# A change to a kernel

A Trainium2 kernel in Tile. Each change is traced through the code before it is run; then its result is given, and at the end why.

## The inputs

From the reference program:

~~~python
D_MODEL = 1024
BATCH = 1
SEQ = 512
DEPTH = 2
CHUNK = 64
N_MIXERS = 2
N_CONV_LAYERS = (DEPTH + 1) // 2
N_SSD_LAYERS = DEPTH // 2
N_MOD = 6
EPS = 1e-6
SC_WIDTH = 3
M_EXPAND = 2
M_D_INNER = M_EXPAND * D_MODEL
M_HEAD_DIM = 64
M_N_HEADS = M_D_INNER // M_HEAD_DIM
M_N_GROUPS = 8
M_HEADS_PER_GROUP = M_N_HEADS // M_N_GROUPS
M_D_STATE = 128
M_CONV_WIDTH = 4
M_CONV_DIM = M_D_INNER + 2 * M_N_GROUPS * M_D_STATE
M_IN_DIM = M_D_INNER + M_CONV_DIM + M_N_HEADS
SSD_CHUNK = CHUNK
D_FF = -(-8 * D_MODEL // (3 * 256)) * 256
DEPTH_2 = 1
HEAD_DIM = 64
A_HEADS = 8
A_KV_HEADS = 2
A_WINDOW = 128
B_HEADS = 8
B_KV_GROUPS = 2
CMP_BLOCK = 32
CMP_STRIDE = 16
CMP_HIDDEN = 256
SLC_BLOCK = 64
SLC_TOPK = 16
NSA_WINDOW = 512
NUM_BUCKETS = 32
MAX_DISTANCE = 128
D_FF_2 = 2816
CONV_WIDTH = 3
Q_BLOCK = 128
NEG = -1e30
BIG = 1e30
A_Q_DIM = A_HEADS * HEAD_DIM
A_KV_DIM = A_KV_HEADS * HEAD_DIM
B_Q_DIM = B_HEADS * HEAD_DIM
B_KV_DIM = B_KV_GROUPS * HEAD_DIM
def setup_inputs(seed=0):
    out = dict(first_inputs(seed))
    for name, value in second_inputs(seed + 1).items():
        if name != "x":
            out[name + "_2"] = value
    return out
def setup_inputs(seed=0):
    import zlib
    import numpy as np
    out = dict(_drawn_inputs(seed))
    spreads = {}
    factors = {'m_conv_b': 7.031,
     'm_d': 3.149,
     'm_norm_g': 8.0,
     'norm_mix_2': 8.0,
     'attn_sinks_2': 64.0,
     'cmp_pos_k_2': 8.0,
     'cmp_pos_v_2': 11.042,
     'norm_ffn_2': 4.268,
     'conv_b_2': 8.0}
    for name, (base, spread) in spreads.items():
        noise = np.random.default_rng([zlib.crc32(name.encode()), seed]).standard_normal(out[name].shape)
        drawn = base * np.exp(spread * noise) if base else spread * noise
        out[name] = __import__('jax').numpy.asarray(drawn.astype(out[name].dtype))
    for name, factor in factors.items():
        out[name] = (out[name] * factor).astype(out[name].dtype)
    return out
~~~

## The kernel

This version passes the check below. Parts that the changes do not touch are left out, as marked.

~~~python
import math
from contextlib import ExitStack
import numpy as np
import concourse.bass as bass
import concourse.tile as tile
from concourse import mybir
from concourse._compat import with_exitstack
from concourse.masks import make_identity
import concourse._compat as _compat
def _warn_once_fixed(msg, *args, **kwargs):
    pass
_compat.warn_once_per_call_stack = _warn_once_fixed
# ... lines 13 to 22 left out
OP = mybir.AluOpType
PSUM = bass.MemoryType.PSUM
EPS = 1e-6
D = 1024
T = 512
FF = 2816
KD = 8
KF = 22
def dram(ap, off, pat):
    return bass.AP(tensor=ap.tensor, offset=ap.offset + off, ap=pat)
class WeightStream:
# ... lines 34 to 42 left out
    def add_in(self, w, cols, kd=KD, group=128):
# ... lines 44 to 46 left out
        for c0, c in cols:
            loads.append(((slice(None), slice(o, o + c)), dram(w, c0, [[row, 128], [128 * row, kd], [1, c]])))
            o += c
        subs = [(slice(None), slice(j, min(j + group, n))) for j in range(0, n, group)]
        self.add(loads, [kd, n], subs)
    def add_out(self, w, half, k0, nk):
        row = w.shape[-1]
        src = dram(w, k0 * 128 * row + half * 512, [[row, 128], [128 * row, nk], [1, 512]])
        subs = [(slice(j, min(j + 2, nk)), slice(None)) for j in range(0, nk, 2)]
        self.add([((slice(None), slice(None)), src)], [nk, 512], subs)
    def _load(self, upto):
        while self.loaded < min(upto + 1, len(self.items)):
# ... lines 59 to 62 left out
            for (sa, sb), src in it["loads"]:
                self.nc.sync.dma_start(it["raw"][:, sa, sb], src)
            self.loaded += 1
    def _split(self, upto):
        while self.split < min(upto + 1, len(self.subs)):
# ... lines 68 to 71 left out
            h = self.pool.tile([128, 1024], F32R, name="wh", bufs=self.sb)
            l = self.pool.tile([128, 1024], F32R, name="wl", bufs=self.sb)
            h = h[:, :a * b].rearrange("p (a b) -> p a b", b=b)
            l = l[:, :a * b].rearrange("p (a b) -> p a b", b=b)
            self.nc.scalar.activation(h, raw, AF.Copy)
            self.nc.vector.tensor_tensor(l, raw, h.bitcast(F32), OP.subtract)
            self.subs[self.split] = (i, (h, l))
            last = self.split + 1 == len(self.subs) or self.subs[self.split + 1][0] != i
            self.split += 1
            if last:
                self._load(i + self.rb)
    def prefetch(self, n):
        self._split(self.used + n - 1)
    def get(self, ahead=None):
        k = self.used
        self.used += 1
        self._split(k + (self.sb - 1 if ahead is None else ahead))
        return self.subs[k][1]
@with_exitstack
def kernel_body(ctx: ExitStack, tc: tile.TileContext, I, out, stop=None):
    nc = tc.nc
    pe, act, dve, pool, sync = nc.tensor, nc.scalar, nc.vector, nc.gpsimd, nc.sync
    const = ctx.enter_context(tc.tile_pool(name="const", bufs=1))
    wpool = ctx.enter_context(tc.tile_pool(name="wpool", bufs=3))
    keep = ctx.enter_context(tc.tile_pool(name="keep", bufs=1))
    phase = {}
    dpool = ctx.enter_context(tc.tile_pool(name="dpool", bufs=1, space=bass.MemoryType.DRAM))
    ctx.enter_context(tc.manual_schedule())
    ws = WeightStream(nc, wpool, 2, 4)
    def ps(name="ps"):
        if name == "pf" and phase["attending"]:
            phase["ring"] ^= 1
            if phase["ring"]:
                name = "ps"
        return psum.tile([128, 512], F32, name=name, bufs={"ps": 5, "py": 2, "pf": 1}[name])
    def open_pool(key, name, **kw):
        st = ExitStack()
        phase[key] = (st, st.enter_context(tc.tile_pool(name=name, bufs=1, **kw)))
    def close_pool(key):
        phase.pop(key)[0].close()
    def work(shape, name, bufs=1, dt=F32):
        return phase["work"][1].tile(shape, dt, name=name, bufs=bufs)
    def hidden(dt=F32):
        return phase["hid"][1].tile([128, T], dt, name="hid", bufs=phase["nhid"])
    def tmp(name="t512", bufs=None, n=512, dt=F32):
        return work([128, n], name, bufs or phase.get("ntmp", 4), dt)
    def col(name="c1", bufs=8, n=1):
        return keep.tile([128, n], F32, name=name, bufs=bufs)
    psum = ctx.enter_context(tc.tile_pool(name="psum", bufs=1, space=PSUM))
# ... lines 121 to 126 stand in the diff
        def outw(w, nk):
            for half in range(2):
                for k in range(0, nk, 4):
                    ws.add_out(w, half, k, min(4, nk - k))
        for j in range(4):
            for g in (1, 2, 0):
                ws.add_in(I["a_w_in"], [(g * D + j * 256, 256)])
        outw(I["a_w_out"], 8)
        for j in range(0, KF // 2):
            ws.add_in(I["f_w_in"][0], [(j * 256, 256)])
            ws.add_in(I["f_w_in"][0], [(FF + j * 256, 256)])
        outw(I["f_w_out"][0], KF)
        ws.add_in(I["m_w_in"][0], [(6144, 32)])
        for g in range(8):
            ws.add_in(I["m_w_in"][0], [(2048 + 256 * g, 256)])
            ws.add_in(I["m_w_in"][0], [(4096 + 128 * g, 128), (5120 + 128 * g, 128)])
            ws.add_in(I["m_w_in"][0], [(256 * g, 256)])
        outw(I["m_w_out"][0], 16)
        for j in range(0, KF // 2):
            ws.add_in(I["f_w_in"][1], [(j * 256, 256)])
            ws.add_in(I["f_w_in"][1], [(FF + j * 256, 256)])
        outw(I["f_w_out"][1], KF)
        w2 = I["w_in_2"][0]
        def cmp_w1(w, i):
            ws.add([((slice(None), slice(None)), dram(w, i * 512 * 256, [[256, 128], [128 * 256, 4], [1, 256]]))],
                   [4, 256], [(slice(None), slice(None))])
# ... lines 153 to 159 stand in the diff
        for c0 in (2072, 1792, 2328, 1024):
            ws.add_in(w2, [(c0, 256)])
        for h in range(2):
            if h:
                for c0 in (2584, 2840):
                    ws.add_in(w2, [(c0, 256)])
            ws.add_in(I["w_up_a_2"][0], [(512 * h, 512)], kd=4, group=256)
        for c0 in range(3096, 4120, 256):
            ws.add_in(w2, [(c0, 256)])
        for h in range(2):
            ws.add_in(I["w_up_b_2"][0], [(512 * h, 512)], kd=4, group=256)
        outw(I["w_out_2"], 8)
        w2 = I["w_ffn_in_2"][0]
        for j in range(0, KF // 2):
            ws.add_in(w2, [(j * 256, 256)])
            ws.add_in(w2, [(FF + j * 256, 256)])
        outw(I["w_ffn_out_2"], KF)
    plan()
    def columns(src, rows, name, where=const):
        dst = where.tile([128, rows], F32, name=name)
        parts = []
        for r0 in range(0, rows, 128):
            n = min(128, rows - r0)
            t = work([128, 128], "tcol", 9)
            pool.dma_start(t[:n], dram(src, r0 * 128, [[128, n], [1, 128]]))
            parts.append((r0, n, t))
        def rest():
            for r0, n, t in parts:
                p = ps()
                pe.transpose(p[:, :n], t[:n], ident[:n, :n])
                dve.tensor_copy(dst[:, r0:r0 + n], p[:, :n])
        return dst, rest
    open_pool("early", "early", side="right")
    early = phase["early"][1]
    open_pool("ada", "ada")
    open_pool("work", "w0")
    c_col = const.tile([128, 8], F32, name="c_col")
# ... lines 197 to 207 left out
    def ada_tile(shape, name, bufs):
        return phase["ada" if "ada" in phase else "work"][1].tile(shape, F32, name=name, bufs=bufs)
# ... lines 210 to 228 left out
            ada_ps[n] = ps("pf")
# ... lines 230 to 251 left out
    def ada_end(n):
        (b, g), acc, p = ada_in.pop(n), ada_acc.pop(n), ps("py")
        for q in range(4):
            pe.matmul(p[32 * q:32 * q + 32, :256], ones[:, :32], acc[:, 256 * q:256 * q + 256], start=True, stop=True,
                      tile_position=(0, 32 * q))
        o = ada_tile([128, 512], "yg", 4)[:, :256]
        dve.scalar_tensor_tensor(o, p[:, :256], float(n % 3 == 1), b, op0=OP.add, op1=OP.add)
        if g is not None:
            dve.tensor_tensor(o, o, g, OP.mult)
        pool.dma_start(dram(mod[0:1, 0:1], n * D, [[256, 4], [1, 256]]), o[::32])
    class Ada:
        def __init__(self, rows):
            self.todo = [(n, s) for n in rows for s in range(8)]
            self.ready = []
            for _ in range(phase["nbig"]):
                self.load()
        def load(self):
            n = len(self.ready)
            if n < len(self.todo):
                self.ready.append(ada_load(*self.todo[n], pool))
        def step(self):
# ... lines 273 to 278 left out
            if self.todo:
                n, s = self.todo.pop(0)
                ada_step(n, s, self.ready.pop(0))
                self.load()
    def row(name, n):
        t = work([128, D], name)
        pool.dma_start(t, dram(mod[0:1, 0:1], n * D, [[0, 128], [1, D]]))
        return t
    def bcast(name, src, off, n=D):
        t = work([128, n], name)
        pool.dma_start(t, dram(src, off, [[0, 128], [1, n]]))
# ... lines 290 to 300 stand in the diff
    def rsqrt(v, n=1):
        y = col(f"r{n}", 4, n)
        pool.tensor_tensor(y, v, mhalf[:, :n], OP.pow)
        return y
    def mean_square(src, n, name="ms"):
        m = col(name, 6)
        junk = work([128, D + 1], "junk", 1, BF16)
        act.activation(junk[:, :n], src, AF.Square, scale=1.0 / 32.0, accum_out=m)
        return m
    class Split:
        def __init__(self):
            self.h = [keep.tile([128, 4, T], F32R, name=f"xh{i}") for i in range(2)]
            self.l = [keep.tile([128, 4, T], F32R, name=f"xl{i}") for i in range(2)]
            self.first = []
        def H(self, kt):
            return self.h[kt // 4][:, kt % 4, :]
        def L(self, kt):
            return self.l[kt // 4][:, kt % 4, :]
    hx = {}
    def scale_rows(b, r, A):
        h = hx[b] = ada_tile([128, D], "big", phase["nbig"])
        n = D // len(A)
        for i, a in enumerate(A):
            sl = slice(n * i, n * i + n)
            dve.scalar_tensor_tensor(h[:, sl], x[b][:, sl], r, a, op0=OP.mult, op1=OP.mult)
    def turn(b, B, X, tag):
        h = hx.pop(b)
        r = []
        for i in range(2):
            p = ps(tag)
            for k in range(4):
                kt = 4 * i + k
                pe.matmul(p[:, k * 128:(k + 1) * 128], h[:, kt * 128:(kt + 1) * 128], ident, is_transpose=True,
                          start=(k == 0), stop=(B is None and k == 3))
            if B is not None:
                B(p, i)
            p3 = p.rearrange("p (k t) -> p k t", k=4)
            act.activation(X.h[i][:, :, b * 128:(b + 1) * 128], p3, AF.Copy)
            r.append(p3)
        return r
    def low(b, r, X):
        sl = slice(b * 128, (b + 1) * 128)
        for i in range(2):
            dve.tensor_tensor(X.l[i][:, :, sl], r[i], X.h[i][:, :, sl].bitcast(F32), OP.subtract)
    def shift_rows(n):
# ... lines 346 to 348 left out
        for o in (0, 32):
            pool.dma_start(t[o:o + 4], dram(mod[0:1, 0:1], n * D, [[128, 4], [512, 2], [1, 128]]))
# ... lines 351 to 355 left out
    def gemm_in(X, w, p, n=128, nk=KD, o=0, k0=0, last=True):
        wh, wl = w
        for kt in range(k0, nk):
            a, b = wh[:, kt, o:o + n], wl[:, kt, o:o + n]
            pe.matmul(p[:n], a, X.H(kt), start=(kt == 0), stop=False)
# ... lines 361 to 374 stand in the diff
        def begin(self, upto):
            while len(self.w) < min(upto, len(self.ns)):
                i = len(self.w)
                self.w.append(ws.get(len(self.ns) - 1 - i))
                self.p.append(ps())
                gemm_half(self.X, self.w[i], self.p[i], self.ns[i], 0)
        def end(self):
            for i, n in enumerate(self.ns):
                gemm_half(self.X, self.w[i], self.p[i], n, 1)
                if i < len(self.ns) - 1:
                    ws.prefetch(i + 1)
            self.X.first = list(zip(self.p, self.ns))
    def gx(X, n=128, tag="ps"):
        if X.first:
            p, m = X.first.pop(0)
            assert m == n
            return p
        return gemm_in(X, ws.get(), ps(tag), n=n)
    TAIL = 6
    class OutHalf:
        def __init__(self, hid, nk, half, bufs=5):
            self.hid, self.nk, self.half, self.bufs = hid, nk, half, bufs
            self.banks = None
            self.tail = TAIL if half else 2
            self.taken = 0
            self.parts, self.W, self.k = {}, {}, 0
        def split(self, k):
            if k < self.nk and k not in self.parts:
                if self.half and k >= self.taken + 2:
# ... lines 404 to 408 left out
                act.activation(h, self.hid[k], AF.Copy)
                dve.tensor_tensor(l, self.hid[k], h.bitcast(F32), OP.subtract)
                self.parts[k] = (h, l)
        def mm(self, k, b):
            if self.banks is None:
                self.banks = [ps(t) for t in (("py", "py", "pf", "ps") if self.half else ("ps",) * 4)]
            h, l = self.parts[k]
            wh, wl = self.W[k]
            s = slice(b * 128, (b + 1) * 128)
            pe.matmul(self.banks[b], h[:, s], wh, start=(k == 0), stop=False)
            pe.matmul(self.banks[b], h[:, s], wl, start=False, stop=False)
            pe.matmul(self.banks[b], l[:, s], wh, start=False, stop=(k == self.nk - 1))
        def weights(self, k):
            if k % 2 == 0:
                w = ws.get(min(3, 3 - (k - self.nk + self.tail) // 2) if self.half else None)
                for j in range(2):
                    self.W[k + j] = (w[0][:, j, :], w[1][:, j, :])
        def early(self, upto, last=6):
            k = self.k
            while k < upto:
                self.split(k)
                if k + 1 < last:
# ... lines 431 to 436 left out
        def run(self, done, following=None):
            k0, nk, self.bufs = self.k, self.nk, 5
            for k in range(k0, nk):
                for j in range(4 if self.half else 3):
# ... lines 441 to 447 left out
                following.split(1)
            for b in range(4):
                for k in range(nk - self.tail, nk):
                    self.mm(k, b)
                done(b, self.banks[b])
# ... lines 453 to 463 stand in the diff
            pool.tensor_scalar(ss[b], m, EPS, None, op0=OP.add)
            yg[b] = ada_tile([128, 512], "yg", 4)
            dve.tensor_tensor(yg[b], bank, G[:, :512], OP.mult)
        def stats(b, bank):
            if gain is not None:
                t[b] = bank
                return
            m = mean_square(bank, 512)
            t[b] = tmp()
            dve.tensor_tensor(t[b], bank, G[:, 512:], OP.mult)
            v = col("v1", 4)
            pool.tensor_tensor(v, m, ss[b], OP.add)
            r1[b] = rsqrt(v)
        def update(b):
            lo, hi = x[b][:, :512], x[b][:, 512:D]
            if gain is None:
                dve.scalar_tensor_tensor(lo, yg[b], r1[b], lo, op0=OP.mult, op1=OP.add)
            dve.scalar_tensor_tensor(hi, t[b], gain if gain is not None else r1[b], hi, op0=OP.mult, op1=OP.add)
            if save:
                pool.dma_start(saved[b * 128:(b + 1) * 128, :], x[b][:, :D])
# ... lines 484 to 494 stand in the diff
            if b > 1:
                tp[b - 2] = turn(b - 2, B, X, "ps")
            if b:
                update(b - 1)
            if b > 1:
                low(b - 2, tp[b - 2], X)
            if b:
                scale_rows(b - 1, rsqrt(ms[b - 1]), [A])
            stats(b, bank)
            if b == 3:
                ws.prefetch(4)
                update(3)
                finish_first(X, F, B, tp, lambda: scale_rows(3, rsqrt(ms[3]), [A]))
# ... lines 508 to 511 left out
    def finish_first(X, F, B, tp, scale_last):
        if 1 not in tp:
            tp[1] = turn(1, B, X, "ps")
# ... lines 515 to 523 left out
    def conv(src, taps, bias):
        y = tmp()
        n = len(taps)
        act.activation(y, src, AF.Identity, bias=bias, scale=taps[-1])
        for d in range(1, n):
            dve.scalar_tensor_tensor(y[:, d:], src[:, :T - d], taps[n - 1 - d], y[:, d:], op0=OP.mult, op1=OP.add)
        return y
    def conv_swiglu(X):
        hid = []
        for j in range(0, KF, 2):
            us = []
            for i in range(2):
                p = gx(X)
                f = j + i
                us.append(conv(p, [cw2[:, 44 * k + f:44 * k + f + 1] for k in range(3)], cb2[:, f:f + 1]))
            if j == KF - 2:
                out = ready(hid, KF)
            for i in range(2):
                p = gx(X)
                f = KF + j + i
# ... lines 544 to 547 left out
                hid.append(h)
# ... lines 549 to 554 left out
    def swiglu(X, fill=None):
        hid = []
        for j in range(0, KF, 2):
            g = []
            for _ in range(2):
# ... lines 560 to 562 left out
                g.append(t)
            if fill and j:
                fill()
            if j == KF - 2:
                out = ready(hid, KF)
            for i, t in enumerate(g):
                p = gx(X)
                if fill and j:
                    fill()
                h = hidden()
                dve.tensor_tensor(h, t, p, OP.mult)
                hid.append(h)
        return hid, out
    def ssd(X):
        wp = phase["work"][1]
        G, R, P = 8, 4, 64
        upper = work([128, 128], "upper")
        pool.memset(upper, 1.0)
        pool.affine_select(upper, upper, pattern=[[1, 128]], compare_op=OP.is_ge, fill=0.0, base=0,
                           channel_multiplier=-1)
        brow = work([128, 32], "brow")
        arow = work([128, 32], "arow")
        drow = work([128, 32], "drow")
        pool.dma_start(brow, dram(I["m_dt_bias"], 0, [[0, 128], [1, 32]]))
        pool.dma_start(arow, dram(I["m_a_log"], 0, [[0, 128], [1, 32]]))
        pool.dma_start(drow, dram(I["m_d"], 0, [[0, 128], [1, 32]]))
        dcol = work([128, 16], "dcol")
        d2 = drow.rearrange("p (f e) -> p f e", e=2)
        for e in range(2):
            dve.tensor_copy(dcol[64 * e:64 * e + 64, :], d2[64 * e:64 * e + 64, :, e])
# ... lines 593 to 599 stand in the diff
        csd = dpool.tile([32, T], F32, name="csd")
        def b3(r):
            return r[:, None, :].to_broadcast(S)
        def r3(t):
            return t.rearrange("p (c h) -> p c h", c=4)
# ... lines 605 to 611 stand in the diff
            act.activation(arow, arow, AF.Exp)
            pool.tensor_scalar(arow, arow, -1.0, None, op0=OP.mult)
            dve.tensor_scalar(q, u, 2.0, None, op0=OP.add)
            dve.reciprocal(q, q)
            dve.tensor_tensor(s, u, q, OP.mult)
# ... lines 617 to 623 left out
        def sum_step():
            pc = ps()
# ... lines 626 to 632 left out
        def row_step():
            pt = ps()
            for c in range(4):
                pe.matmul(pt[:32, 128 * c:128 * c + 128], v[:, 32 * c:32 * c + 32], upper, start=True, stop=True)
            act.activation(csT[:32], pt[:32], AF.Copy)
# ... lines 638 to 642 left out
        def gemm(n):
            banks[n] = gx(X, tag={4: "py", 5: "pf"}.get(n % 6, "ps"))
        def pre(g, i):
            f = (2 * g, 2 * g + 1, 16 + g, 24 + g)[i]
            st.setdefault(g, {})[f"y{i}"] = conv(banks.pop(6 * g + i), [mconv[:, 32 * k + f:32 * k + f + 1] for k in range(4)],
# ... lines 648 to 653 left out
        def post(g, i):
# ... lines 655 to 671 left out
        def seg_exp(g):
            seg = st[g]["seg"]
            act.activation(seg, seg, AF.Exp)
        def ce_exp(g):
# ... lines 676 to 696 left out
        def turn_b(g):
# ... lines 698 to 703 left out
        def part2(g):
# ... lines 705 to 736 left out
        def part4(g, j):
            d = st[g]
            p = ps("py")
            for e in range(2):
                h = 2 * j + e
                for c in range(4):
                    o = p[64 * e:64 * e + 64, cut(c)]
                    pe.matmul(o, d["xdt"][:, c, 64 * h:64 * h + 64], d["seg"][:, h, cut(c)], start=True, stop=(c == 0),
                              tile_position=(0, 64 * e))
                    if c:
                        pe.matmul(o, d["S"][c][:, 64 * h:64 * h + 64], d["ce"][:, h, cut(c - 1)], start=False, stop=True,
                                  tile_position=(0, 64 * e))
# ... lines 749 to 757 left out
        def part5(g):
            d = st[g]
            p = ps("pf" if g == G - 1 else "ps")
# ... lines 761 to 765 left out
            dve.tensor_scalar(v, p[:, :4], EPS, None, op0=OP.add)
            d["r"] = rsqrt(v, 4)
        def part6(g):
            d = st.pop(g)
            p = ps("pf" if g == G - 1 else "ps")
            for c in range(4):
                pe.matmul(p[:, cut(c)], d["r"][:, c:c + 1].to_broadcast([128, 128]), ident, start=True, stop=True)
            for j in range(2):
# ... lines 774 to 776 left out
                hid.append(h)
        todo = {}
        def at(n, *fs):
            todo.setdefault(n, []).extend(fs)
        def do(f, *a):
            return lambda: f(*a)
        at(2, do(pre, 0, 0), do(pre, 0, 1), dt_step, do(fin, 0, 0), do(fin, 0, 1))
        at(4, row_step, sum_step, do(post, 0, 4), do(post, 0, 2))
        at(5, do(post, 0, 5), do(post, 0, 3), do(part2, 0), do(decays, 0))
        at(6, do(turn_b, 0), do(pre, 1, 0), do(seg_exp, 0), do(ce_exp, 0))
        at(7, do(part1, 0), do(part3, 0), do(fin, 1, 0), do(post, 1, 1))
        at(8, do(part4, 0, 0), do(part4, 0, 1))
        at(9, do(part5, 0))
        for g in range(1, G):
            n, end = 6 * g, g == G - 1
            if g > 1:
                at(n, do(post, g, 0))
                at(n + 1, do(post, g, 1))
            at(n + (1 if g > 1 else 2), do(decays, g))
            at(n + 2, do(post, g, 2))
            if end:
                at(n + 3, do(post, g, 3), do(part2, g), do(turn_b, g), do(seg_exp, g), do(ce_exp, g))
                at(n + 4, do(part3, g), do(part1, g))
            else:
                at(n + 3, do(pre, g, 3), do(seg_exp, g), do(ce_exp, g), do(fin, g, 3), do(part2, g))
                at(n + 4, do(turn_b, g))
                if g == 1:
                    at(10, do(part6, 0))
            at(n + 4, do(post, g, 4))
            at(n + 5, do(post, g, 5))
            if not end:
                at(n + 5, do(part3, g), do(part1, g))
            if not end:
                at(n + 7, do(part4, g, 0), do(part4, g, 1))
                at(n + 8, do(part5, g))
                at(n + 9, do(part6, g))
        out = OutHalf(hid, 2 * G, 0, 2)
        at(6 * G - 3, do(out.split, 0), do(out.split, 1))
        for n in range(6 * G):
            gemm(n)
            for f in todo.pop(n, []):
# ... lines 818 to 828 left out
    def bias_tables():
# ... lines 830 to 832 left out
        last = work([32, 8], "last")
        dve.memset(tab, -1e30)
        sync.dma_start(tab[:32], I["rel_bias_table_2"])
        sync.dma_start(last, dram(I["rel_bias_table_2"], 31 * 16 + 8, [[0, 32], [1, 8]]))
        pool.memset(cmp_bias[:, :, :15], 0.0)
        pool.memset(cmp_bias[:, :, 31:], -1e30)
        yield
# ... lines 840 to 862 left out
    def attention(X):
# ... lines 864 to 887 left out
        def q_stack(p, g):
            r = []
            a, b = halves(g)
            for e in range(2):
                r.append(att.tile([128, T], F32R, name="qs", bufs=8))
# ... lines 893 to 896 left out
        def k_stack(p, n):
            l = work([128, T], f"kl{n}", 1, F32R)
            r = []
            for g in range(2):
                h = work([128, T], f"kh{n}", 2, F32R)
                a, b = halves(g)
                act.activation(h[a], p[a], AF.Copy)
                act.activation(h[b], p[a], AF.Copy)
                r.append((h, l))
# ... lines 906 to 913 left out
        def v_copy(p):
            t = tmp()
            act.activation(t, p, AF.Copy)
            return t
        def v_stack(t, n):
            q = ps()
            for c in range(4):
                pe.transpose(q[:, 128 * c:128 * c + 128], t[:, 128 * c:128 * c + 128], ident)
            q4 = q.rearrange("p (c g e) -> p g c e", c=4, g=2)
            r = []
            for g in range(2):
                r.append(work([128, T], n, 2, F32R).rearrange("p (c e) -> p c e", c=4))
                act.activation(r[g][:, :, :64], q4[:, g], AF.Copy)
# ... lines 927 to 929 left out
        def gemm_steps(out, n=128, X=X, nk=KD, w=None, o=0, ahead=2):
            wh, wl = w or ws.get(2)
            p = ps("pf")
            for kt in range(nk):
                a, b = wh[:, kt, o:o + n], wl[:, kt, o:o + n]
                pe.matmul(p[:n], a, X.H(kt), start=(kt == 0), stop=False)
                pe.matmul(p[:n], a, X.L(kt), start=False, stop=False)
                pe.matmul(p[:n], b, X.H(kt), start=False, stop=(kt == nk - 1))
                if kt == ahead:
# ... lines 939 to 944 stand in the diff
                t = att.tile([128, T], F32, name="ga", bufs=8)
                u = att.tile([128, T], F32, name="ga", bufs=8)
                self.blk, self.u = t[:, :256], t[:, 256:]
                self.parts = [[v[:, :256], v[:, 256:]] for v in (u.bitcast(F32R), work([128, T], "cb", 2, F32R))]
            def prepare(self, s):
# ... lines 950 to 957 left out
            def divide(self, s):
                h, l = self.parts[s % 2]
                act.activation(h, self.blk, AF.Copy)
                dve.tensor_tensor(l, self.blk, h.bitcast(F32), OP.subtract)
            def stage(self, s):
                wh, wl = ws.get(2)
                if s == 0:
                    self.p = ps()
                p = self.p[:64, :256]
                h, l = self.parts[s % 2]
                for j in range(4):
                    c = slice(64 * j, 64 * j + 64)
                    pe.matmul(p, h[:, c], wh[:, j, :], start=(s == 0 and j == 0), stop=False)
                    pe.matmul(p, l[:, c], wh[:, j, :], start=False, stop=False)
                    pe.matmul(p, h[:, c], wl[:, j, :], start=False, stop=(s == 3 and j == 3))
# ... lines 973 to 977 left out
            def gelu(self, p):
                h, u = self.blk[:64], self.u[:64]
                act.activation(h, p, AF.Copy)
# ... lines 981 to 1017 left out
        class Split4:
# ... lines 1019 to 1026 left out
            def H(self, kt):
                return self.parts[kt][0]
            def L(self, kt):
                return self.parts[kt][1]
        class Parts:
            def __init__(self, pairs):
                self.pairs = pairs
            def H(self, kt):
                return self.pairs[kt // 2][0][:, kt % 2, :]
            def L(self, kt):
                return self.pairs[kt // 2][1][:, kt % 2, :]
        YB = Split4(yB)
        def fillers():
            b = []
            def wait(key, n):
                while done[key] < n:
                    yield "unit"
            cmp = []
            for key, pos in (("kc", pos_k), ("vc", pos_v)):
                yield from gemm_steps(b)
                p = b.pop()
                z = []
                for g in range(2):
                    t = att.tile([128, T], F32, name="ga", bufs=8)
                    a = halves(g)[0]
                    act.activation(t[:64], p[a], AF.Copy)
                    z.append(t)
# ... lines 1054 to 1059 left out
                cmp.append(c)
            def k_sel():
                yield from gemm_steps(b)
                val["ks"] = k_stack(b.pop(), 1)
            def v_sel():
                yield from gemm_steps(b, ahead=7)
# ... lines 1066 to 1081 stand in the diff
                r = []
                for _ in range(2):
                    yield from gemm_steps(b, ahead=7 if g == 0 else 2)
                    r += q_stack(b.pop(), g)
                val[f"qB{g}"] = r
            def products():
                yield from v_sel()
                yield from gate()
                yield from wait("S", 4)
                yield from queries(0)
            def gate_a(a):
                yield from gemm_steps(b)
                t = att.tile([128, T], F32, name="ga", bufs=8)
                act.activation(t, b.pop(), AF.Tanh, scale=0.5)
                a.append(t)
            yield from k_sel()
            rest = products()
            for c in cmp:
                for s in range(4):
                    if s > 1 and c is cmp[0]:
                        later(1, lambda: cmp[1].prepare(s - 2))
                    yield c.stage(s)
                    for _ in range(4):
                        while (r := next(rest)) == "unit":
                            yield r
                        yield
            yield from rest
            A = []
            for _ in range(2):
                yield from gate_a(A)
            yield from wait("S", 8)
            yield from gemm_steps(b)
            val["kw"] = k_stack(b.pop(), 0)
            yield from gemm_steps(b)
            t = v_copy(b.pop())
            later(7, lambda: val.__setitem__("vw", v_stack(t, "cb")))
            for _ in range(2):
                yield from gate_a(A)
            yield from queries(1)
            yield from wait("Y", 8)
            YA = Parts(yA)
            for h in range(2):
                if h:
                    A = []
# ... lines 1126 to 1134 left out
            for i in range(8):
# ... lines 1136 to 1140 left out
                if i == 4 or i == 5:
                    yield from wait("B", 4)
# ... lines 1143 to 1145 left out
                begun.append((w, ps("pf")))
# ... lines 1147 to 1167 left out
        class Unit:
# ... lines 1169 to 1250 left out
            def weights(self):
# ... lines 1252 to 1257 left out
                if kind != "a":
                    drain("gates")
                    dve.tensor_tensor(z, z, val["gates"][:, self.qb, "csw".index(kind), self.hs], OP.mult)
# ... lines 1261 to 1287 left out
                    Y[0] = ps("py")
# ... lines 1289 to 1295 left out
            def collect(self, Yb):
# ... lines 1297 to 1304 left out
                if self.kind == "a":
                    if qb == 0:
                        yA.append([att.tile([128, 2, T], F32R, name="ya", bufs=4) for _ in range(2)])
# ... lines 1308 to 1317 left out
        for _ in range(4):
# ... lines 1319 to 1325 left out
        due, tasks, first = {}, {}, 0
# ... lines 1327 to 1374 left out
        phase.update(attending=False)
# ... lines 1376 to 1388 left out
        for kt in range(2):
            gemm_in(YB, w, p, nk=kt + 1, o=128 * (i % 2), k0=kt, last=False)
            yield
    def merge(YB, ga, gb, begun):
        hid = []
        for k in range(8):
            if k > 3 and k % 2 == 0:
                w = ws.get(3 if k == 6 else 2)
            if k == 7:
                out = ready(hid, 8)
            if begun:
                w, p = begun.pop(0)
                gemm_in(YB, w, p, nk=4, o=128 * (k % 2), k0=2)
                if k == 1:
                    ws.prefetch(2)
            else:
                p = gemm_in(YB, w, ps(), nk=4, o=128 * (k % 2))
# ... lines 1406 to 1408 left out
            hid.append(h)
        return hid, out
    phase["nbig"] = 8
    params = [
# ... lines 1413 to 1421 left out
    aconv, mconv, mconvb, mnorm, cw2, cb2, pos_k, pos_v = (p[0] for p in params)
    bias_row = dpool.tile([16, 384], F32, name="bias_row")
    bias_rep = dpool.tile([128, 16, 384], F32, name="bias_rep")
    cmp_bias = const.tile([128, 8, 55], F32, name="cmp_bias")
    raws = {n: [] for n in range(2)}
    for k in range(3):
        raws[1].append(ada_load(1, k, sync))
    tables = bias_tables()
    next(tables)
    ada_begin(1, sync, dve)
# ... lines 1432 to 1459 stand in the diff
    dve.tensor_reduce(odd, ident[:64, :64].rearrange("p (a b) -> p a b", b=2)[:, :, 1], axis=mybir.AxisListType.X, op=OP.add)
    dve.tensor_scalar(sign, odd, -2.0, 1.0, op0=OP.mult, op1=OP.add)
    rows[0] = ada_first_end(0)
    parts, low0 = (ada_tile([128, 512], "yg", 4)[:64] for _ in range(2))
    dve.tensor_scalar(low0, rows[0], odd, None, op0=OP.mult)
    act.activation(parts.bitcast(F32R), rows[0], AF.Copy)
    dve.scalar_tensor_tensor(parts.bitcast(F32R), parts, sign, low0, op0=OP.mult, op1=OP.add)
    def B(p, i):
        q = slice(32 * i, 32 * i + 2)
        for k in range(4):
            c = slice(128 * k, 128 * k + 128)
            pe.matmul(p[:, c], parts[q, c].bitcast(F32R), one[q], start=False, stop=(k == 3))
    X = Split()
    F = First(X, [128] * 4)
    tp = {}
    for b in range(2):
# ... lines 1476 to 1482 stand in the diff
    phase["nhid"] = 8
    open_pool("hid", "h0")
    open_pool("work", "w1")
    hid = []
    def fill_a(k):
        for _ in range(3 if k in (2, 4, 6, 8) else 2):
            ada.step()
    for j in range(0, 8, 2):
        k = 3 * (j // 2)
        cs = []
        for _ in range(2):
            p = gx(X)
            t = tmp()
            act.activation(t, p, AF.Copy)
            cs.append(t)
        fill_a(k)
        ys = []
        for i in range(2):
# ... lines 1501 to 1504 left out
            ys.append(conv(u, [aconv[:, 8 * k + f:8 * k + f + 1] for k in range(3)], 0.0))
# ... lines 1506 to 1508 left out
        for i in range(2):
# ... lines 1510 to 1512 left out
            hid.append(h)
        fill_a(k + 2)
    X = sublayer_out(hid, 8, row("rowG", 2), row("rowA", 4), shift_rows(3), [128] * 4, begun=begun)
# ... lines 1516 to 1518 left out
    phase.update(nhid=KF, nbig=2)
# ... lines 1520 to 1523 left out
    X = sublayer_out(hid, KF, row("rowG", 5), row("rowA", 7), shift_rows(6), [32, 128, 128, 128], begun=begun)
    close_pool("work")
    close_pool("hid")
    phase["nhid"] = 16
    phase["nbig"] = 2
    open_pool("hid", "h1")
    open_pool("work", "w2")
    phase["ntmp"] = 3
    hid, begun = ssd(X)
    close_pool("work")
    phase["ntmp"] = 4
    open_pool("work", "w3")
    X = sublayer_out(hid, 16, row("rowG", 8), row("rowA", 10), shift_rows(9), [128] * 4, begun=begun)
    close_pool("work")
    close_pool("hid")
    phase["nhid"] = KF
# ... lines 1540 to 1542 left out
    X = sublayer_out(hid, KF, row("rowG", 11), bcast("rowA", I["norm_mix_2"], 0), None, [128] * 4, save=True, begun=begun)
# ... lines 1544 to 1547 left out
    phase["nhid"] = 8
    open_pool("att", "att")
    phase["ntmp"] = 2
# ... lines 1551 to 1553 left out
    open_x("x1", saved)
    phase["ntmp"] = 4
    open_pool("hid", "h3", side="right")
    open_pool("work", "w6")
    hid, begun = merge(*att)
    X = sublayer_out(hid, 8, None, bcast("rowA", I["norm_ffn_2"], 0), None, [128] * 4, gain=0.5, begun=begun)
# ... lines 1560 to 1566 stand in the diff
    sublayer_out(hid, KF, None, bcast("rowA", I["norm_final_2"], 0), None, gain=1.0, begun=begun)
    close_pool("work")
    close_pool("hid")
    close_pool("x")
_INS = ['x', 'c', 'ada_w', 'ada_b', 'norm_g', 'a_w_in', 'a_conv_w', 'a_w_out', 'm_w_in', 'm_conv_w', 'm_conv_b',
# ... lines 1572 to 1591 left out
def kernel(**inputs):
# ... lines 1593 to 1595 left out
    from concourse import mybir as _mybir
    from concourse.bass_utils import run_bass_kernel_spmd as _run
# ... lines 1598 to 1603 left out
    outs = [nc.dram_tensor(f"out_{i}_dram", s, _mybir.dt.from_np(_np.dtype(d)), kind="ExternalOutput").ap()
            for i, (s, d) in enumerate(_OUTS)]
# ... lines 1606 to 1609 left out
~~~

## The check

Each version is built for the chip and then run in the instruction-level simulator with its race detector on. The run must end, and the outputs must be finite and agree with the reference within bounds. A version can fail by a data race, a semaphore race, a deadlock, NaN or inf, wrong values, a read of memory that it has not written, or a refusal by the build. The simulator fills memory that was never written with NaN and refuses most reads of bytes that still belong to an earlier tile. Tile gives a tile its slot at its first write; tiles of one tag take their slots in the order in which the code first writes them, while other ready work may be reordered; a deadlock over slots is found when the kernel is built.

## Change 1, to the kernel above

~~~diff
--- before.py
+++ after.py
@@ -121,6 +121,8 @@
     phase.update(ring=0, attending=False)
     ident = const.tile([128, 128], F32, name="ident")
     make_identity(nc, ident)
+    strips = const.tile([128, 32], F32, name="strips")
+    nc.vector.tensor_reduce(strips, ident.rearrange("p (k h) -> p h k", k=4), axis=mybir.AxisListType.X, op=OP.add)
     ones = const.tile([128, 128], F32, name="ones")
     nc.gpsimd.memset(ones, 1.0)
     def plan():
@@ -153,7 +155,7 @@
         for c0, n in ((0, 256), (256, 256), (512, 256), (1280, 256), (1536, 128)):
             ws.add_in(w2, [(c0, n)])
         stages = iter([(w, i) for w in (I["cmp_w1_k_2"], I["cmp_w1_v_2"]) for i in range(4)])
-        for c0, n in ((1664, 128), (2048, 24), (768, 128), (896, 128)):
+        for c0, n in ((1664, 128), (2048, 32), (768, 128), (896, 128)):
             cmp_w1(*next(stages))
             ws.add_in(w2, [(c0, n)])
             cmp_w1(*next(stages))
@@ -290,11 +292,14 @@
         return t
     x = []
     saved = dpool.tile([T, D], F32, name="saved")
-    def open_x(name, src):
+    def open_x(name, src, blocks=range(4)):
         open_pool("x", name, side="right")
         x[:] = [phase["x"][1].tile([128, D + 1], F32, name=f"x{b}") for b in range(4)]
         for b in range(4):
             pool.memset(x[b][:, D:], 32.0 * math.sqrt(EPS))
+        load_x(src, blocks)
+    def load_x(src, blocks):
+        for b in blocks:
             sync.dma_start(x[b][:, :D], dram(src, b * 128 * D, [[D, 128], [1, D]]))
     mhalf = const.tile([128, 8], F32, name="mhalf")
     pool.memset(mhalf, -0.5)
@@ -361,14 +366,22 @@
             pe.matmul(p[:n], a, X.L(kt), start=False, stop=False)
             pe.matmul(p[:n], b, X.H(kt), start=False, stop=(last and kt == nk - 1))
         return p
+    def strip(kt, n):
+        if n > 32:
+            return slice(0, n), {}, kt == 0, kt == KD - 1
+        z = 32 * (kt % 4)
+        return slice(z, z + 32), {"tile_position": (0, z)}, kt < 4, kt >= KD - 4
     def gemm_half(X, w, p, n, half):
         wh, wl = w
         s = slice(256 * half, 256 * half + 256)
+        terms = [(wh, kt) for kt in range(KD)] + [(wl, kt) for kt in range(KD)] if n <= 32 else \
+            [(v, kt) for kt in range(KD) for v in (wh, wl)]
+        for v, kt in terms:
+            o, at, first, _ = strip(kt, n)
+            pe.matmul(p[o, s], v[:, kt, :n], X.H(kt)[:, s], start=first and v is wh, stop=False, **at)
         for kt in range(KD):
-            pe.matmul(p[:n, s], wh[:, kt, :n], X.H(kt)[:, s], start=(kt == 0), stop=False)
-            pe.matmul(p[:n, s], wl[:, kt, :n], X.H(kt)[:, s], start=False, stop=False)
-        for kt in range(KD):
-            pe.matmul(p[:n, s], wh[:, kt, :n], X.L(kt)[:, s], start=False, stop=(kt == KD - 1))
+            o, at, _, last = strip(kt, n)
+            pe.matmul(p[o, s], wh[:, kt, :n], X.L(kt)[:, s], start=False, stop=last, **at)
     class First:
         def __init__(self, X, ns):
             self.X, self.ns, self.w, self.p = X, ns, [], []
@@ -453,11 +466,20 @@
     def sublayer_out(hid, nk, G, A, B, first=None, gain=None, save=False, begun=None):
         yg, ss, t, r1, ms, tp = {}, {}, {}, {}, {}, {}
         X = Split() if first else None
+        if not first:
+            half = work([128, 1], "half")
+            pool.memset(half, 0.5)
         F = First(X, first) if first else None
         def half_done(b, bank):
             if gain is not None:
                 xb = x[b][:, :512]
                 dve.scalar_tensor_tensor(xb, bank, gain, xb, op0=OP.mult, op1=OP.add)
+                if not first:
+                    m = mean_square(xb, 512)
+                    pool.tensor_scalar(m, m, 1024.0, 1024.0 * EPS, op0=OP.mult, op1=OP.add)
+                    pool.tensor_tensor(x[b][:, D:], m, half, OP.pow)
+                    hx[b] = ada_tile([128, D], "big", phase["nbig"])
+                    dve.tensor_tensor(hx[b][:, :512], xb, A[:, :512], OP.mult)
                 return
             m = mean_square(bank, 512)
             ss[b] = col("ss", 4)
@@ -484,11 +506,13 @@
             ms[b] = mean_square(x[b], D + 1)
         def tail_done(b, bank):
             if not first:
-                stats(b, bank)
-                update(b)
-                h = ada_tile([128, D], "big", phase["nbig"])
-                dve.scalar_tensor_tensor(h, x[b][:, :D], rsqrt(ms[b]), A, op0=OP.mult, op1=OP.mult)
-                sync.dma_start(dram(out, b * 128 * D, [[D, 128], [1, D]]), h)
+                hi = x[b][:, 512:D]
+                dve.scalar_tensor_tensor(hi, bank, gain, hi, op0=OP.mult, op1=OP.add)
+                h, r = hx.pop(b), rsqrt(mean_square(x[b][:, 512:], 513))
+                act.activation(h[:, :512], h[:, :512], AF.Copy, scale=r)
+                dve.scalar_tensor_tensor(h[:, 512:], hi, r, A[:, 512:], op0=OP.mult, op1=OP.mult)
+                for i in range(2):
+                    sync.dma_start(dram(out, b * 128 * D + 512 * i, [[D, 128], [1, 512]]), h[:, 512 * i:512 * i + 512])
                 return
             if b == 3:
                 ws.prefetch(2)
@@ -593,7 +617,7 @@
         pool.dma_start(bias_rep, dram(bias_row[0:1, 0:1], 0, [[0, 128], [384, 16], [1, 384]]))
         p_dt = gx(X, 32)
         dtT = tmp()
-        act.activation(dtT[:32], p_dt[:32], AF.Copy)
+        act.activation(dtT, p_dt, AF.Copy)
         S = [128, 4, 32]
         v, u, s, s2, q, dt = (work([128, 128], n) for n in ("dv", "du", "dte", "ds", "dq", "dt"))
         cs, dte, dec, csT = u, s, s2, dtT
@@ -605,7 +629,7 @@
         def dt_step():
             p = ps()
             for c in range(4):
-                pe.transpose(p[:, 32 * c:32 * c + 32], dtT[:32, 128 * c:128 * c + 128], ident[:32, :32])
+                pe.matmul(p[:, 32 * c:32 * c + 32], dtT[:, 128 * c:128 * c + 128], strips, start=True, stop=True)
             dve.tensor_tensor(r3(v), r3(p[:, :128]), b3(brow), OP.add)
             dve.scalar_tensor_tensor(u, v, -1.0, v, op0=OP.mult, op1=OP.max)
             act.activation(u, u, AF.Exp, scale=-1.0)
@@ -939,6 +963,17 @@
                     ws.prefetch(3)
                 yield
             out.append(p)
+        def strip_steps(out):
+            wh, wl = ws.get(2)
+            p = ps("pf")
+            for i, (w, x) in enumerate(((wh, X.H), (wh, X.L), (wl, X.H))):
+                for k in range(0, KD, 4):
+                    for kt in range(k, k + 4):
+                        o, at, first, last = strip(kt, 32)
+                        pe.matmul(p[o], w[:, kt, :32], x(kt), start=(first and i == 0), stop=(last and i == 2), **at)
+                    yield
+            ws.prefetch(3)
+            out.append(p)
         class Compress:
             def __init__(self, z, pos, key):
                 self.z, self.pos, self.key = z, pos, key
@@ -1066,16 +1101,17 @@
                 t = v_copy(b.pop())
                 later(7, lambda: val.__setitem__("vs", v_stack(t, "v1")))
             def gate():
-                yield from gemm_steps(b, 24, ahead=7)
+                yield from strip_steps(b)
                 t = tmp()
-                act.activation(t[:24], b.pop()[:24], AF.Tanh, scale=0.5)
+                act.activation(t, b.pop(), AF.Copy)
                 def turned():
                     p = ps()
                     for c in range(4):
-                        pe.transpose(p[:, 24 * c:24 * c + 24], t[:24, 128 * c:128 * c + 128], ident[:24, :24])
+                        pe.matmul(p[:, 32 * c:32 * c + 32], t[:, 128 * c:128 * c + 128], strips, start=True, stop=True)
                     gates = work([128, 4, 3, 8], "gates")
-                    dve.tensor_scalar(gates, p[:, :96].rearrange("p (c h b) -> p c b h", c=4, h=8), 1.0, 0.5,
-                                      op0=OP.add, op1=OP.mult)
+                    act.activation(gates, p[:, :128].rearrange("p (c f) -> p c f", c=4)[:, :, :24]
+                                   .rearrange("p c (h b) -> p c b h", h=8), AF.Tanh, scale=0.5)
+                    dve.tensor_scalar(gates, gates, 1.0, 0.5, op0=OP.add, op1=OP.mult)
                     val["gates"] = gates
                 later(8, turned)
             def queries(g):
@@ -1432,28 +1468,31 @@
     ada_begin(0, sync, dve)
     for k in range(3, 8):
         raws[1].append(ada_load(1, k, sync))
-    open_x("x0", I["x"])
+    open_x("x0", I["x"], (0, 1))
     for k in range(8):
         raws[0].append(ada_load(0, k, sync, True))
     ws._load(0)
+    load_x(I["x"], (2, 3))
     rows = {}
     for n in (1, 0):
         for k in range(8):
             ada_first(n, k, raws[n][k])
+            if n == 0:
+                if k == 9:
+                    next(tables)
+                for p in params[:2] if k == 1 else params[2:4] if k == 1+1 else params[4:6] if k == 1+2 else params[6:] if k == 1+3 else []:
+                    p[1]()
         if n:
             next(tables)
             rows[1] = ada_first_end(1)
+            next(tables)
             A = []
             for q in range(2):
                 p = ps()
                 pe.matmul(p, ones[32 * q:32 * q + 1, :], rows[1][32 * q:32 * q + 1, :], start=True, stop=True)
                 A.append(p)
-            r0 = [rsqrt(mean_square(x[b], D + 1)) for b in range(4)]
             for b in range(2):
-                scale_rows(b, r0[b], A)
-            next(tables)
-            for p in params:
-                p[1]()
+                scale_rows(b, rsqrt(mean_square(x[b], D + 1)), A)
     one = work([64, 128], "one", 1, F32R)
     act.activation(one, ones[:64], AF.Copy)
     odd, sign = work([64, 1], "odd"), work([64, 1], "sign")
@@ -1476,7 +1515,7 @@
         tp[b] = turn(b, B, X, "py")
         low(b, tp[b], X)
         ws.prefetch(b + 1)
-        scale_rows(b + 2, r0[b + 2], A)
+        scale_rows(b + 2, rsqrt(mean_square(x[b + 2], D + 1)), A)
     finish_first(X, F, B, tp, lambda: None)
     ada = Ada((2, 3, 4))
     close_pool("work")
@@ -1560,7 +1599,7 @@
     close_pool("work")
     close_pool("att")
     close_pool("hid")
-    phase["nhid"] = KF
+    phase.update(nhid=KF, nbig=4)
     open_pool("hid", "h4")
     open_pool("work", "w7")
     hid, begun = conv_swiglu(X)
~~~

### Trace

1. The hunks in order.
- `strips` [128,32] in `const`, reduced from `ident`.
- Gate weight load widened from (2048,24) to (2048,32).
- `open_x` gains `blocks`; `load_x` is new.
- `strip`; `gemm_half` writes 32-partition strips when n ≤ 32.
- `half` [128,1] when `not first`.
- `half_done`, final call: partial square sum into `x[b][:, D:]`; `hx[b]`, tag "big".
- `tail_done`, final call: norm over 513 columns, two output DMAs.
- `dtT` copies 128 partitions.
- `dt_step`: matmul with `strips` replaces the transpose.
- `strip_steps`, with `ps("pf")`.
- `gate`: copy, matmul with `strips`, Tanh afterwards.
- Start-up: x blocks 2, 3 load later; `params` closures move into the n=0 loop; `next(tables)` moves; `r0` goes.
- `scale_rows(b + 2, ...)` forms its own rsqrt.
- `nbig=4` in the last phase.

2. `strips`. In `"p (k h) -> p h k", k=4` the column is 32k+h and the sum runs over k, so `strips[p,h]` is 1 where p mod 32 = h. VectorE writes it after `make_identity`, and Tile orders later TensorE reads. All 128×32 elements are written.

3. Do the strip groups in `gemm_half` disturb each other's written-bits? Only the `first` list `[32, 128, 128, 128]` reaches n=32. Half 0 writes columns 0..255. The terms (wh,0)..(wh,3) have `kt < 4` and `v is wh`, so they start at z=0,32,64,96. The Trainium skill, PSUM — Partial Sum Buffer, states that a first matmul clears the bank's bits only on the quadrants it writes, and that groups in different quadrants are independent. Terms (wh,4..7), all (wl,·) and the `X.L` terms then add, with stop on kt 4..7. Quadrant q holds the sum over kt=q and q+4, three products each.
Half 1 starts again and clears the bits of columns 0..255. Those sums are finished, the data stays, and no later matmul touches them. For n=128, `strip` gives `slice(0,128)`, no tile position, start at (wh,0), stop at kt=7, and the order wh,wl per kt: the earlier sequence.

4. Are the strip matmuls legal operands? `wh` and `X.H` are F32R tiles. The output `p[32:64, s]` begins at partition 32 with `tile_position=(0, 32)`, so the column tile equals the output's start partition, and the row tile is 0 for all four. The same page records that float32r matmuls force the column-group mask to 0xf. It also records that silicon cleared only the quadrants written. Every column-tiled matmul printed in the earlier version (`ada_end`) uses the F32 `ones`, and the dtypes in `part4` are left out. Whether the builder accepts a float32r matmul at column tile 32, 64 or 96, the Trainium skill does not say. This question stays open. By the written-quadrant rule the arithmetic is right.

5. `dtT` and `dt_step`. Both halves together write all 128 partitions × 512 columns of `p_dt`, so `act.activation(dtT, p_dt, AF.Copy)` reads written PSUM. For chunk c, the matmul gives out[t,h] = Σ_p dtT[p,128c+t]·strips[p,h], the four quadrant partials added and transposed. Four single-matmul groups write columns 0..31, 32..63, 64..95 and 96..127, each with start and stop. Later clears touch bits only. `csT` aliases `dtT` and is written in `row_step` at slot 4, after `dt_step` at slot 2; Tile orders that write behind the reads.

6. `strip_steps` and `gate`. Columns 2048..2079 lie inside `w_in_2`, which is read up to 4119. The extra 8 are finite weights of the next block. The `ws.get(2)` count is one, as in `gemm_steps`. Start falls on i=0, kt 0..3; stop falls on i=2, kt 4..7; all 128×512 elements are written. After the `strips` matmul, `[:, :, :24]` keeps f = 3h+b per chunk, matching the old `(c h b)` with h=8. Tanh at scale 0.5, then (t+1)·0.5, is unchanged. The PSUM input has three free dims.
Does the smaller yield count starve `next(rest)`? The loop takes 2×4×4 = 32 non-"unit" yields. `products` supplies 8 + 6 + 16 = 30. That is short, so a recount is needed against the earlier version: 8 + 8 + 16 = 32, exactly the 32 taken.

7. That count followed through. `v_sel` is one `gemm_steps` with nk=8: 8 yields. `strip_steps` yields once per (i,k): i in 0..2, k in {0,4}: 6 yields. `wait("S", 4)` yields only "unit", which `while (r := next(rest)) == "unit"` passes on without counting. `queries(0)` runs `gemm_steps` twice: 16 yields. The total is 30.
- cmp[0], s=0,1: calls 1..8, `v_sel`.
- cmp[0], s=2: calls 9..12, strip yields 1..4.
- cmp[0], s=3: calls 13, 14, strip yields 5, 6; calls 15, 16, queries yields 1, 2.
- cmp[1], s=0..2: calls 17..28, queries yields 3..14.
- cmp[1], s=3: calls 29, 30, queries yields 15, 16. Call 31 runs the last `q_stack`, sets `val["qB0"]`, and `products` returns.

`next(rest)` has no default, so call 31 raises StopIteration inside the generator `fillers`, which Python turns into a RuntimeError. In the earlier version call 32 took the last yield and `yield from rest` finished the tail. The driver of `fillers` is left out. A handler for StopIteration there would not catch RuntimeError, and `fillers` must run past this point to supply "kw" and `queries(1)`. The error arises while the kernel is being traced.

8. The shift also moves the `ws.get` order. `plan` queues per pair: stage, column block, stage. Before, the first queries `get` came at call 17, after cmp[1].stage(0). The plan order is k-stage0 first, which `k_sel` precedes in the code, so the mapping rests on omitted lines. Now that `get` comes at call 15, before cmp[1].stage(0), so two weight blocks would swap. Tracing reaches this swap before step 7's error, and a [4,256] stage block indexed at kt ≥ 4 in `gemm_steps` would itself be refused at build.

9. Final norm. With m = Σlo²/1024, `x[:,D]` = sqrt(Σlo² + 1024·EPS). The 513-column mean square is (Σhi² + Σlo² + 1024·EPS)/1024 = mean + EPS, which is correct. Four `hx` tiles live until `tail_done`, and `nbig=4` covers them.

10. Start-up. `k == 9` never occurs for k in 0..7. The `next(tables)` calls remain three in total. `params` slices [:2], [2:4], [4:6], [6:] run at k=1..4 and cover all eight. Blocks 2, 3 are loaded before `mean_square(x[b + 2], D + 1)`. Two "ps" banks in `A` stay held while the closures rotate through the other three.

11. Weighing. The values in steps 2, 3, 5 and 9 hold. Two yields fewer in `gate` break the interleaving in `fillers`: the weight order shifts at call 15 and `next(rest)` is exhausted at call 31. Both happen at trace time on every schedule. The float32r column tiling of step 4 is a further possible refusal. The forecast is that the build stops before any simulation.

Verdict before the run: the build refuses it (chance of passing: 4 in 100).

### Result

The version was refused by the build.

~~~text
AssertionError: matmul output free dimension mismatch: expected 128 (rhs free dimension), but got 256
  line 1199, in pump: while n > 0 and tick() not in ("unit", "end"):
  line 1190, in tick: r = next(fill, "end")
  line 1139, in fillers: yield c.stage(s)
  line 1005, in stage: pe.matmul(p, h[:, c], wh[:, j, :], start=(s == 0 and j == 0), stop=False)
~~~

## Trying a fix

Step 8 found it. `strip_steps` yields 6 times where `gemm_steps` yielded 8, so `queries(0)` takes its block before `cmp[1].stage(0)`. That stage then holds the `(768, 128)` block: rhs 128, output `p[:64, :256]` 256. A repair must supply eight yields, at their source.

~~~diff
--- before.py
+++ after.py
@@ -968,10 +968,12 @@
             p = ps("pf")
             for i, (w, x) in enumerate(((wh, X.H), (wh, X.L), (wl, X.H))):
-                for k in range(0, KD, 4):
-                    for kt in range(k, k + 4):
-                        o, at, first, last = strip(kt, 32)
-                        pe.matmul(p[o], w[:, kt, :32], x(kt), start=(first and i == 0), stop=(last and i == 2), **at)
-                    yield
-            ws.prefetch(3)
+                for kt in range(KD):
+                    o, at, first, last = strip(kt, 32)
+                    pe.matmul(p[o], w[:, kt, :32], x(kt), start=(first and i == 0), stop=(last and i == 2), **at)
+                    n = KD * i + kt + 1
+                    if n == 3 * KD:
+                        ws.prefetch(3)
+                    if n % 3 == 0:
+                        yield
             out.append(p)
         class Compress:
~~~

The 24 matmuls keep their order and now yield after every third: 8 yields, 32 with `v_sel` and `queries(0)`. Each `ws.get` returns to its planned place, and `prefetch(3)` again precedes the eighth yield. The trace already passed the float32r strips of `gemm_half`, which eases step 4. What remains are faults the early stop may have hidden: the space for `nbig=4` and `half` in the last phase, and slot order in the changed start-up. These weigh moderately. Chance of passing: 77 in 100.

The patched version was refused by the build.

~~~text
DOES NOT COMPILE: (Matmult: I-4727)Source Kernel "kernel:"File "kernel.py",line 381 [INTERNAL_ERROR] [NCC_IXCG864] ISA check failed
 6# 0x00005649829F659B in bin/walrus_driver
[cut]
~~~

### A second try, on top of the first

The first fault is gone: tracing ended, and the code generator now refuses what step 4 left open. The message is cut and names no operand, only `Matmult: I-4727` and line 381. Counted from the hunk header `+366,22`, line 381 is the first `pe.matmul` of `gemm_half`. For n=128 it is the earlier instruction; for n=32 the change gives its F32R operands `tile_position` (0, z). The PSUM page of the Trainium skill says float32r forces column group 0xf, which contradicts a column tile at 32, 64 or 96, so that pairing is the likely fault. `ada_end` column-tiles 32 outputs over 128 rows in F32 and builds. The repair tried here supplies F32 operands to every strip matmul, both loops of `gemm_half` and `strip_steps` alike. A bitcast keeps the strips; dropping the positions would undo them.

~~~diff
--- before.py
+++ after.py
@@ -372,4 +372,6 @@
         z = 32 * (kt % 4)
         return slice(z, z + 32), {"tile_position": (0, z)}, kt < 4, kt >= KD - 4
+    def plain(a, n):
+        return a.bitcast(F32) if n <= 32 else a
     def gemm_half(X, w, p, n, half):
         wh, wl = w
@@ -379,8 +381,8 @@
         for v, kt in terms:
             o, at, first, _ = strip(kt, n)
-            pe.matmul(p[o, s], v[:, kt, :n], X.H(kt)[:, s], start=first and v is wh, stop=False, **at)
+            pe.matmul(p[o, s], plain(v[:, kt, :n], n), plain(X.H(kt)[:, s], n), start=first and v is wh, stop=False, **at)
         for kt in range(KD):
             o, at, _, last = strip(kt, n)
-            pe.matmul(p[o, s], wh[:, kt, :n], X.L(kt)[:, s], start=False, stop=last, **at)
+            pe.matmul(p[o, s], plain(wh[:, kt, :n], n), plain(X.L(kt)[:, s], n), start=False, stop=last, **at)
     class First:
         def __init__(self, X, ns):
@@ -970,5 +972,6 @@
                 for kt in range(KD):
                     o, at, first, last = strip(kt, 32)
-                    pe.matmul(p[o], w[:, kt, :32], x(kt), start=(first and i == 0), stop=(last and i == 2), **at)
+                    pe.matmul(p[o], plain(w[:, kt, :32], 32), plain(x(kt), 32), start=(first and i == 0),
+                              stop=(last and i == 2), **at)
                     n = KD * i + kt + 1
                     if n == 3 * KD:
~~~

The strips now have the operand dtype, row count and column positions that `ada_end` already builds with. The stored words are the same, and F32 products are no coarser. Order, start and stop flags and the eight yields stay. The cut message leaves the dtype inferred, not proven. Accumulating F32 groups over column tiles is not printed elsewhere, though single ones are, and the simulator has yet to judge start-up and the final norm. Chance of passing: 77 in 100.

The patched version passed the check.

The run confirms that the eight yields and the F32 strips together pass; not run on a chip. The patch cures both refusals and keeps the strips, giving up float32r there. It does not show that `strip_steps` needed F32: the refusal placed at line 381 lies in `gemm_half`, and no run tested the second loop or `strip_steps` alone. The first try's "must supply eight yields" is stricter than the code: the first `get` of `queries(0)` must come after `cmp[1].stage(0)`, at call 17 or later, so `strip_steps` needs at least eight yields, and nine to eleven would keep the order of the `get` calls too.

## Why change 1 failed

The weight stream is a fixed queue: `plan` sets the order and each `ws.get` takes the next block, whoever asks. Each `get` inside `rest` must therefore fall between the two stages whose blocks surround its own in `plan`. The eight yields of `gemm_steps`, two stages' worth of `next(rest)` calls, kept that before the change; six do not.

After (1536,128), `plan` queues k0, (1664,128), k1, k2, (2048,32), k3, v0, (768,128), v1, v2, (896,128), v3. The early `ws.get(2)` of `queries(0)` took v0. Calls 15 and 16 traced only kt=0 and 1, which fit its [4,256] shape, so the refusal waited for the next stage.

The second fault appeared once tracing ended. A float32r matmul sets the full column group, by the Trainium skill's PSUM page, which does not fit a column tile at 32, 64 or 96; the patch gives the strips F32 operands. That the dtype caused the refusal is inferred, and the passing run, with F32 at the same positions, bears it out. Before the change, `gemm_half` passed no `tile_position` at any n.

On a chip. The build refuses this version, so no program exists and nothing reaches a chip.

The trace in hindsight. Step 8 decided the first refusal: the `get` at call 15 swaps two blocks, ahead of step 7's error. Its refusing line is wrong: "indexed at kt ≥ 4 in `gemm_steps`" is never reached, since kt=0 and 1 are all that is traced before `stage` is refused. Step 8's "the mapping rests on omitted lines" is also not so: the earlier version passes, so each of its stages took a [4,256] block, and the printed order of stages and products fits the queue only with k0 at `cmp[0].stage(0)`. Step 7's exhaustion at call 31 recounts correctly but was not run; the patched version has 32 yields. Step 11's "Both happen at trace time" is therefore false: the swap stops the trace after call 16, so call 31 is never made. Step 4's open question decided the second refusal: tracing accepted the float32r strips, code generation refused a matmul of `gemm_half`, and the patched version passes with F32 operands. Step 10's total of three `next(tables)` calls is correct.

To carry over. When a change alters the number of yields in a generator that is interleaved by a fixed `next()` count with other consumers of one ordered weight queue, replay the `get` calls against the planned order and compare each block's shape with its first use. When it adds column tiles, check the operand dtype too: passing the trace does not mean that code generation accepts the instruction.
